# Attention value products in the first block regrouped from one head at a time to a pair of heads, with a new schedule in the score/transpose loop

A Trainium2 kernel in Tile, reviewed for correctness before it was run.

## The reference

~~~python
import math
import jax, jax.numpy as jnp
from jax import lax
import numpy as np
D_MODEL = 1024
BATCH = 1
SEQ = 256
DEPTH = 1
N_META = 16
BLOCK = 128
PAD_FRONT = BLOCK - N_META
N_HEADS = 8
QK_NOPE = 64
QK_ROPE = 32
V_DIM = 64
Q_LORA = 256
KV_LORA = 128
ROPE_THETA = 10000.0
ATTN_SCALE = (QK_NOPE + QK_ROPE) ** -0.5
ATTN_WIDTH = N_HEADS * V_DIM
CONV_DIM = 512
CONV_GROUPS = 8
CONV_W = 3
MIX_WIDTH = ATTN_WIDTH + CONV_DIM
IN_COLS = Q_LORA + KV_LORA + QK_ROPE + 3 * CONV_DIM
SPLITS = [Q_LORA, Q_LORA + KV_LORA, Q_LORA + KV_LORA + QK_ROPE,
          Q_LORA + KV_LORA + QK_ROPE + CONV_DIM, Q_LORA + KV_LORA + QK_ROPE + 2 * CONV_DIM]
N_GROUPS = 4
EXPERTS_PER_GROUP = 8
N_EXPERTS = N_GROUPS * EXPERTS_PER_GROUP
TOP_K = 2
D_FF = 256
EPS = 1e-6
NEG_INF = -1e30
def rms_norm(x, g):
    xf = x.astype(jnp.float32)
    y = xf * lax.rsqrt(jnp.mean(xf * xf, axis=-1, keepdims=True) + EPS)
    return (y * g.astype(jnp.float32)).astype(x.dtype)
def rope_angles(pos):
    inv_freq = 1.0 / (ROPE_THETA ** (jnp.arange(0, QK_ROPE, 2, dtype=jnp.float32) / QK_ROPE))
    ang = pos.astype(jnp.float32)[..., None] * inv_freq
    return jnp.cos(ang), jnp.sin(ang)
def apply_rope(x, cos, sin):
    xf = x.astype(jnp.float32)
    x1, x2 = jnp.split(xf, 2, axis=-1)
    return jnp.concatenate([x1 * cos - x2 * sin, x2 * cos + x1 * sin], axis=-1).astype(x.dtype)
def causal_block_attention(q_nope, q_rope, k_nope, k_rope, v):
    bsz, plen = q_nope.shape[0], q_nope.shape[1]
    nb = plen // BLOCK
    qn = q_nope.reshape(bsz, nb, BLOCK, N_HEADS, QK_NOPE).transpose(1, 0, 2, 3, 4)
    qr = q_rope.reshape(bsz, nb, BLOCK, N_HEADS, QK_ROPE).transpose(1, 0, 2, 3, 4)
    starts = jnp.arange(nb, dtype=jnp.int32) * BLOCK
    k_idx = jnp.arange(plen, dtype=jnp.int32)
    def one_block(args):
        qn_b, qr_b, s0 = args
        s = (jnp.einsum('bqhd,bkhd->bhqk', qn_b, k_nope, preferred_element_type=jnp.float32)
             + jnp.einsum('bqhr,bkr->bhqk', qr_b, k_rope, preferred_element_type=jnp.float32)) * ATTN_SCALE
        q_idx = s0 + jnp.arange(BLOCK, dtype=jnp.int32)
        mask = (k_idx[None, :] >= PAD_FRONT) & (k_idx[None, :] <= q_idx[:, None])
        s = jnp.where(mask[None, None], s, NEG_INF)
        p = jax.nn.softmax(s, axis=-1).astype(v.dtype)
        return jnp.einsum('bhqk,bkhd->bqhd', p, v)
    out = lax.map(one_block, (qn, qr, starts))
    return out.transpose(1, 0, 2, 3, 4).reshape(bsz, plen, N_HEADS * V_DIM)
def hybrid_mixer(h, cos, sin, w_in, q_norm, w_uq, kv_norm, w_ukv, conv_w,
                 attn_out_norm, conv_out_norm, w_out):
    bsz = h.shape[0]
    hp = jnp.pad(h, ((0, 0), (PAD_FRONT, 0), (0, 0)))
    plen = hp.shape[1]
    z = hp @ w_in
    c_q, c_kv, k_pe, gate_b, gate_c, x_in = jnp.split(z, SPLITS, axis=-1)
    q = (rms_norm(c_q, q_norm) @ w_uq).reshape(bsz, plen, N_HEADS, QK_NOPE + QK_ROPE)
    q_nope = q[..., :QK_NOPE]
    q_rope = apply_rope(q[..., QK_NOPE:], cos[:, :, None, :], sin[:, :, None, :])
    kv = (rms_norm(c_kv, kv_norm) @ w_ukv).reshape(bsz, plen, N_HEADS, QK_NOPE + V_DIM)
    k_nope, v = kv[..., :QK_NOPE], kv[..., QK_NOPE:]
    k_rope = apply_rope(k_pe, cos, sin)
    attn = causal_block_attention(q_nope, q_rope, k_nope, k_rope, v)
    u = gate_c * x_in
    u_pad = jnp.pad(u, ((0, 0), (CONV_W - 1, 0), (0, 0)))
    y = sum(conv_w[k] * u_pad[:, k:k + plen] for k in range(CONV_W))
    conv = gate_b * y
    merged = jnp.concatenate([rms_norm(attn[:, PAD_FRONT:], attn_out_norm),
                              rms_norm(conv[:, PAD_FRONT:], conv_out_norm)], axis=-1)
    return merged @ w_out
def hier_moe(h, w_group_router, b_group_router, w_expert_router, b_expert_router,
             w_gate, w_up, w_down, w_sh_gate, w_sh_up, w_sh_down):
    bsz, slen, d = h.shape
    t = h.reshape(-1, d)
    g_prob = jax.nn.softmax((t @ w_group_router).astype(jnp.float32) + b_group_router.astype(jnp.float32), axis=-1)
    g_w, g_idx = lax.top_k(g_prob, 1)
    e_logits = ((t @ w_expert_router).astype(jnp.float32) + b_expert_router.astype(jnp.float32))
    e_logits = e_logits.reshape(-1, N_GROUPS, EXPERTS_PER_GROUP)
    e_logits = jnp.take_along_axis(e_logits, g_idx[:, :, None], axis=1)[:, 0]
    e_prob = jax.nn.softmax(e_logits, axis=-1)
    e_w, e_idx = lax.top_k(e_prob, TOP_K)
    e_w = e_w / jnp.sum(e_w, axis=-1, keepdims=True)
    weights = g_w * e_w
    eid = g_idx * EXPERTS_PER_GROUP + e_idx
    combine = jnp.einsum('nk,nke->ne', weights,
                         jax.nn.one_hot(eid, N_EXPERTS, dtype=jnp.float32)).astype(t.dtype)
    a = jnp.einsum('nd,edf->nef', t, w_gate)
    b = jnp.einsum('nd,edf->nef', t, w_up)
    hid = jax.nn.silu(a) * b * combine[:, :, None]
    routed = jnp.einsum('nef,efd->nd', hid, w_down)
    shared = (jax.nn.silu(t @ w_sh_gate) * (t @ w_sh_up)) @ w_sh_down
    return (routed + shared).reshape(bsz, slen, d)
def first_inputs(seed: int = 0) -> dict:
    key = jax.random.key(seed)
    ks = jax.random.split(key, 32)
    f32 = jnp.float32
    def nrm(k, shape, fan_in):
        return jax.random.normal(k, shape, f32) * (fan_in ** -0.5)
    def gain(k, shape):
        return 1.0 + 0.05 * jax.random.normal(k, shape, f32)
    L = DEPTH
    return {
        "x": jax.random.normal(ks[0], (BATCH, SEQ, D_MODEL), f32),
        "positions": jnp.broadcast_to(jnp.arange(SEQ, dtype=jnp.int32), (BATCH, SEQ)),
        "meta_tokens": jax.random.normal(ks[1], (N_META, D_MODEL), f32),
        "pre_mix_norm": gain(ks[2], (L, D_MODEL)),
        "w_in": nrm(ks[3], (L, D_MODEL, IN_COLS), D_MODEL),
        "q_norm": gain(ks[4], (L, Q_LORA)),
        "w_uq": nrm(ks[5], (L, Q_LORA, N_HEADS * (QK_NOPE + QK_ROPE)), Q_LORA),
        "kv_norm": gain(ks[6], (L, KV_LORA)),
        "w_ukv": nrm(ks[7], (L, KV_LORA, N_HEADS * (QK_NOPE + V_DIM)), KV_LORA),
        "conv_w": nrm(ks[8], (L, CONV_W, CONV_DIM), CONV_W),
        "attn_out_norm": gain(ks[9], (L, ATTN_WIDTH)),
        "conv_out_norm": gain(ks[10], (L, CONV_DIM)),
        "w_out": nrm(ks[11], (L, MIX_WIDTH, D_MODEL), MIX_WIDTH),
        "post_mix_norm": gain(ks[12], (L, D_MODEL)),
        "pre_ffn_norm": gain(ks[13], (L, D_MODEL)),
        "w_group_router": nrm(ks[14], (L, D_MODEL, N_GROUPS), D_MODEL),
        "b_group_router": 0.01 * jax.random.normal(ks[15], (L, N_GROUPS), f32),
        "w_expert_router": nrm(ks[16], (L, D_MODEL, N_EXPERTS), D_MODEL),
        "b_expert_router": 0.01 * jax.random.normal(ks[17], (L, N_EXPERTS), f32),
        "w_gate": nrm(ks[18], (L, N_EXPERTS, D_MODEL, D_FF), D_MODEL),
        "w_up": nrm(ks[19], (L, N_EXPERTS, D_MODEL, D_FF), D_MODEL),
        "w_down": nrm(ks[20], (L, N_EXPERTS, D_FF, D_MODEL), D_FF),
        "w_sh_gate": nrm(ks[21], (L, D_MODEL, D_FF), D_MODEL),
        "w_sh_up": nrm(ks[22], (L, D_MODEL, D_FF), D_MODEL),
        "w_sh_down": nrm(ks[23], (L, D_FF, D_MODEL), D_FF),
        "post_ffn_norm": gain(ks[24], (L, D_MODEL)),
    }
def first_block(x, positions, meta_tokens, pre_mix_norm, w_in, q_norm, w_uq, kv_norm, w_ukv, conv_w,
              attn_out_norm, conv_out_norm, w_out, post_mix_norm, pre_ffn_norm,
              w_group_router, b_group_router, w_expert_router, b_expert_router,
              w_gate, w_up, w_down, w_sh_gate, w_sh_up, w_sh_down, post_ffn_norm):
    bsz = x.shape[0]
    meta = jnp.broadcast_to(meta_tokens[None].astype(x.dtype), (bsz, N_META, D_MODEL))
    h = jnp.concatenate([meta, x], axis=1)
    rope_pos = jnp.concatenate([
        jnp.zeros((bsz, PAD_FRONT), jnp.int32),
        jnp.broadcast_to(jnp.arange(N_META, dtype=jnp.int32), (bsz, N_META)),
        positions.astype(jnp.int32) + N_META], axis=1)
    cos, sin = rope_angles(rope_pos)
    for l in range(DEPTH):
        mix = hybrid_mixer(rms_norm(h, pre_mix_norm[l]), cos, sin, w_in[l], q_norm[l], w_uq[l],
                           kv_norm[l], w_ukv[l], conv_w[l], attn_out_norm[l], conv_out_norm[l], w_out[l])
        h = h + rms_norm(mix, post_mix_norm[l])
        ffn = hier_moe(rms_norm(h, pre_ffn_norm[l]), w_group_router[l], b_group_router[l],
                       w_expert_router[l], b_expert_router[l], w_gate[l], w_up[l], w_down[l],
                       w_sh_gate[l], w_sh_up[l], w_sh_down[l])
        h = h + rms_norm(ffn, post_ffn_norm[l])
    return h[:, N_META:]
LRU_WIDTH = D_MODEL
LRU_BLOCKS = 16
LRU_BLOCK_W = LRU_WIDTH // LRU_BLOCKS
LRU_C = 8.0
CONV_W_2 = 4
ATT_HEADS = 16
ATT_HEAD_DIM = 64
ATT_WIDTH = ATT_HEADS * ATT_HEAD_DIM
Q_BLOCK = 128
D_FF_2 = 4 * D_MODEL
PLE_DIM = 256
NORM_EPS = 1e-6
IN_SPLITS = [LRU_WIDTH, LRU_WIDTH, ATT_WIDTH, ATT_WIDTH, ATT_WIDTH, D_MODEL, D_MODEL]
IN_WIDTH = sum(IN_SPLITS)
def rmsnorm(x, g):
    x32 = x.astype(jnp.float32)
    y = x32 * lax.rsqrt(jnp.mean(x32 * x32, axis=-1, keepdims=True) + NORM_EPS)
    return (y * g.astype(jnp.float32)).astype(x.dtype)
def causal_depthwise_conv(x, w, b):
    S = x.shape[1]
    xp = jnp.pad(x, ((0, 0), (CONV_W_2 - 1, 0), (0, 0)))
    y = b
    for k in range(CONV_W_2):
        y = y + w[k] * xp[:, k:k + S]
    return y
def rg_lru(x, w_r, b_r, w_i, b_i, lam):
    B, S, W = x.shape
    xb = x.reshape(B, S, LRU_BLOCKS, LRU_BLOCK_W)
    r = jax.nn.sigmoid((jnp.einsum('bsnc,ncd->bsnd', xb, w_r).reshape(B, S, W) + b_r).astype(jnp.float32))
    i = jax.nn.sigmoid((jnp.einsum('bsnc,ncd->bsnd', xb, w_i).reshape(B, S, W) + b_i).astype(jnp.float32))
    log_a = -LRU_C * r * jax.nn.softplus(-lam.astype(jnp.float32))
    a = jnp.exp(log_a)
    mult = jnp.sqrt(-jnp.expm1(2.0 * log_a))
    u = mult * (i * x.astype(jnp.float32))
    def combine(left, right):
        a_l, u_l = left
        a_r, u_r = right
        return a_l * a_r, a_r * u_l + u_r
    _, h = lax.associative_scan(combine, (a, u), axis=1)
    return h.astype(x.dtype)
def stick_breaking_attention(q, k, v):
    B, H, S, Dh = q.shape
    n_blk = S // Q_BLOCK
    scale = Dh ** -0.5
    q_blocks = q.reshape(B, H, n_blk, Q_BLOCK, Dh).transpose(2, 0, 1, 3, 4)
    key_pos = jnp.arange(S)
    def one_block(args):
        q_blk, blk = args
        z = jnp.einsum('bhqd,bhkd->bhqk', q_blk, k).astype(jnp.float32) * scale
        q_pos = blk * Q_BLOCK + jnp.arange(Q_BLOCK)
        causal = key_pos[None, :] < q_pos[:, None]
        log_1m = jnp.where(causal, jax.nn.log_sigmoid(-z), 0.0)
        suffix = lax.cumsum(log_1m, axis=3, reverse=True) - log_1m
        att = jnp.where(causal, jnp.exp(jax.nn.log_sigmoid(z) + suffix), 0.0)
        return jnp.einsum('bhqk,bhkd->bhqd', att.astype(v.dtype), v)
    out = lax.map(one_block, (q_blocks, jnp.arange(n_blk)))
    return out.transpose(1, 2, 0, 3, 4).reshape(B, H, S, Dh)
def second_inputs(seed: int = 0) -> dict:
    key = jax.random.key(seed)
    ks = jax.random.split(key, 24)
    f32 = jnp.float32
    def nrm(k, shape, fan_in):
        return jax.random.normal(k, shape, f32) * (fan_in ** -0.5)
    def gain(k, shape):
        return 1.0 + 0.02 * jax.random.normal(k, shape, f32)
    u = jax.random.uniform(ks[10], (DEPTH, LRU_WIDTH), f32, 0.9, 0.999)
    a0 = u ** (1.0 / LRU_C)
    lam = jnp.log(a0) - jnp.log1p(-a0)
    return {
        'x': jax.random.normal(ks[0], (BATCH, SEQ, D_MODEL), f32),
        'p': jax.random.normal(ks[1], (DEPTH, BATCH, SEQ, PLE_DIM), f32),
        'norm_mix_g': gain(ks[2], (DEPTH, D_MODEL)),
        'w_in': nrm(ks[3], (DEPTH, D_MODEL, IN_WIDTH), D_MODEL),
        'conv_w': nrm(ks[4], (DEPTH, CONV_W_2, LRU_WIDTH), CONV_W_2),
        'conv_b': 0.02 * jax.random.normal(ks[5], (DEPTH, LRU_WIDTH), f32),
        'w_rgate': nrm(ks[6], (DEPTH, LRU_BLOCKS, LRU_BLOCK_W, LRU_BLOCK_W), LRU_BLOCK_W),
        'b_rgate': 0.02 * jax.random.normal(ks[7], (DEPTH, LRU_WIDTH), f32),
        'w_igate': nrm(ks[8], (DEPTH, LRU_BLOCKS, LRU_BLOCK_W, LRU_BLOCK_W), LRU_BLOCK_W),
        'b_igate': 0.02 * jax.random.normal(ks[9], (DEPTH, LRU_WIDTH), f32),
        'lru_lambda': lam,
        'w_br_lru': nrm(ks[11], (DEPTH, LRU_WIDTH, D_MODEL), LRU_WIDTH),
        'w_br_att': nrm(ks[12], (DEPTH, ATT_WIDTH, D_MODEL), ATT_WIDTH),
        'w_out': nrm(ks[13], (DEPTH, D_MODEL, D_MODEL), D_MODEL),
        'norm_mlp_g': gain(ks[14], (DEPTH, D_MODEL)),
        'w_mlp_up': nrm(ks[15], (DEPTH, D_MODEL, D_FF_2), D_MODEL),
        'w_mlp_down': nrm(ks[16], (DEPTH, D_FF_2, D_MODEL), D_FF_2),
        'norm_ple_g': gain(ks[17], (DEPTH, D_MODEL)),
        'w_ple_gate': nrm(ks[18], (DEPTH, D_MODEL, D_MODEL), D_MODEL),
        'w_ple': nrm(ks[19], (DEPTH, PLE_DIM, D_MODEL), PLE_DIM),
        'norm_final_g': gain(ks[20], (D_MODEL,)),
    }
def second_block(x, p, norm_mix_g, w_in, conv_w, conv_b, w_rgate, b_rgate, w_igate, b_igate,
              lru_lambda, w_br_lru, w_br_att, w_out, norm_mlp_g, w_mlp_up, w_mlp_down,
              norm_ple_g, w_ple_gate, w_ple, norm_final_g):
    B, S, _ = x.shape
    split_idx = [int(s) for s in np.cumsum(IN_SPLITS)[:-1]]
    for l in range(DEPTH):
        h = rmsnorm(x, norm_mix_g[l])
        proj = h @ w_in[l]
        u_x, u_g, q, k, v, g_lru, g_att = jnp.split(proj, split_idx, axis=-1)
        c = causal_depthwise_conv(u_x, conv_w[l], conv_b[l])
        y_lru = rg_lru(c, w_rgate[l], b_rgate[l], w_igate[l], b_igate[l], lru_lambda[l]) * jax.nn.gelu(u_g)
        to_heads = lambda t: t.reshape(B, S, ATT_HEADS, ATT_HEAD_DIM).transpose(0, 2, 1, 3)
        y_att = stick_breaking_attention(to_heads(q), to_heads(k), to_heads(v))
        y_att = y_att.transpose(0, 2, 1, 3).reshape(B, S, ATT_WIDTH)
        merged = jax.nn.sigmoid(g_lru) * (y_lru @ w_br_lru[l]) + jax.nn.sigmoid(g_att) * (y_att @ w_br_att[l])
        x = x + merged @ w_out[l]
        h2 = rmsnorm(x, norm_mlp_g[l])
        x = x + jnp.square(jax.nn.relu(h2 @ w_mlp_up[l])) @ w_mlp_down[l]
        h3 = rmsnorm(x, norm_ple_g[l])
        x = x + jax.nn.sigmoid(h3 @ w_ple_gate[l]) * (p[l] @ w_ple[l])
    return rmsnorm(x, norm_final_g)
def setup_inputs(seed=0):
    out = dict(first_inputs(seed))
    for name, value in second_inputs(seed + 1).items():
        if name != "x":
            out[name + "_2"] = value
    return out
def reference(
    x, positions, meta_tokens, pre_mix_norm, w_in, q_norm, w_uq, kv_norm, w_ukv, conv_w,
    attn_out_norm, conv_out_norm, w_out, post_mix_norm, pre_ffn_norm, w_group_router,
    b_group_router, w_expert_router, b_expert_router, w_gate, w_up, w_down, w_sh_gate, w_sh_up,
    w_sh_down, post_ffn_norm, p_2, norm_mix_g_2, w_in_2, conv_w_2, conv_b_2, w_rgate_2,
    b_rgate_2, w_igate_2, b_igate_2, lru_lambda_2, w_br_lru_2, w_br_att_2, w_out_2,
    norm_mlp_g_2, w_mlp_up_2, w_mlp_down_2, norm_ple_g_2, w_ple_gate_2, w_ple_2, norm_final_g_2,
):
    x = first_block(
        x, positions, meta_tokens, pre_mix_norm, w_in, q_norm, w_uq, kv_norm, w_ukv, conv_w,
        attn_out_norm, conv_out_norm, w_out, post_mix_norm, pre_ffn_norm, w_group_router,
        b_group_router, w_expert_router, b_expert_router, w_gate, w_up, w_down, w_sh_gate,
        w_sh_up, w_sh_down, post_ffn_norm,
    )
    return second_block(
        x, p_2, norm_mix_g_2, w_in_2, conv_w_2, conv_b_2, w_rgate_2, b_rgate_2, w_igate_2,
        b_igate_2, lru_lambda_2, w_br_lru_2, w_br_att_2, w_out_2, norm_mlp_g_2, w_mlp_up_2,
        w_mlp_down_2, norm_ple_g_2, w_ple_gate_2, w_ple_2, norm_final_g_2,
    )
_drawn_inputs = setup_inputs
def setup_inputs(seed=0):
    import zlib
    import numpy as np
    out = dict(_drawn_inputs(seed))
    spreads = {}
    factors = {'b_group_router': 4.257,
     'b_expert_router': 2.755,
     'norm_mix_g_2': 7.537,
     'conv_b_2': 3.743,
     'b_rgate_2': 31.076,
     'b_igate_2': 23.48,
     'norm_mlp_g_2': 16.132,
     'norm_ple_g_2': 200.0,
     'norm_final_g_2': 22.251,
     'p_2': 8.426,
     'w_ple_gate_2': 18.304,
     'w_ple_2': 8.485}
    for name, (base, spread) in spreads.items():
        noise = np.random.default_rng([zlib.crc32(name.encode()), seed]).standard_normal(out[name].shape)
        drawn = base * np.exp(spread * noise) if base else spread * noise
        out[name] = __import__('jax').numpy.asarray(drawn.astype(out[name].dtype))
    for name, factor in factors.items():
        out[name] = (out[name] * factor).astype(out[name].dtype)
    return out
~~~

## The kernel before

This version passed the check below.

Parts that the change does not touch are left out, as marked.

~~~python
from contextlib import ExitStack
from itertools import chain as chain_iter, zip_longest
import concourse.bass as bass
import concourse.tile as tile
from concourse import mybir
F32 = mybir.dt.float32
F32R = mybir.dt.float32r
BF16 = mybir.dt.bfloat16
I32 = mybir.dt.int32
ACTF = mybir.ActivationFunctionType
ALU = mybir.AluOpType
AX = mybir.AxisListType
PSUM = bass.MemoryType.PSUM
EPS = 1e-6
NEG = -1e30
T = 256
D = 1024
NM = 16
TP = T + NM
C = 32
NE = 128 // C
NG = 32 // NE
def body(tc, I, out):
# ... lines 24 to 27 left out
    const = ctx.enter_context(tc.tile_pool(name="const", bufs=1))
    small = ctx.enter_context(tc.tile_pool(name="small", bufs=4))
    w_a = ctx.enter_context(tc.tile_pool(name="w_a", bufs=5))
    psum = ctx.enter_context(tc.tile_pool(name="psum", bufs=8, space=PSUM))
    def bank(name="ps"):
        return psum.tile([128, 512], F32, tag="ps", name=name)
    def mm3(o, l, r, start, stop, skip=False):
        pe.matmul(o, lhsT=l[0], rhs=r[0], start=start, stop=False, skip_group_check=skip)
        pe.matmul(o, lhsT=l[0], rhs=r[1], start=False, stop=False, skip_group_check=skip)
        pe.matmul(o, lhsT=l[1], rhs=r[0], start=False, stop=stop, skip_group_check=skip)
    def mm24(o, l, r, rows=False):
        ks = ((0, 0), (0, 1), (1, 0))
# ... lines 40 to 42 left out
    ident = const.tile([128, 128], F32, name="ident")
    identb = const.tile([128, 128], BF16, name="identb")
    maskb = const.tile([128, 128], BF16, name="maskb")
    ltb = const.tile([128, 128], BF16, name="ltb")
    onesb = const.tile([128, 128], BF16, name="onesb")
    ramp = const.tile([128, 32], F32, name="ramp")
    slot1 = const.tile([128, C], F32, name="slot1")
    qmask = const.tile([128, NE], F32, name="qmask")
    ones_n = {n: const.tile([128, 1], F32, name=f"ones{n}") for n in (128, 256, 512, D)}
    xres = const.tile([128, 2, D], F32, name="xres")
    gains = const.tile([8, 128], F32, name="gains")
    gfT = const.tile([128, 8], F32, name="gfT")
    rb = const.tile([128, 36], F32, name="rb")
    vT2 = const.tile([128, 96], F32, name="vT2")
    cpl = const.tile([128, 2, 8], F32, name="cpl")
# ... lines 58 to 75 left out
    def rsqrt_steps(ms, eng=dve):
        p, n = ms.shape
        t = small.tile([p, 4 * n], F32, tag=f"rs{p}_{n}", name="rs")
        x, y, h, q = [t[:, k * n:k * n + n] for k in range(4)]
        def steps():
# ... lines 81 to 86 left out
            for _ in range(3):
                yield
                if eng is dve:
                    for k in range(n):
                        c = slice(k, k + 1)
                        dve.scalar_tensor_tensor(q[:, c], y[:, c], y[:, c], x[:, c], op0=ALU.mult, op1=ALU.mult)
                else:
# ... lines 94 to 108 left out
    def gain():
        r = []
        for hf in range(2):
            ps = bank("gain")
            for c in range(4):
                pe.matmul(ps[:, 128 * c:128 * c + 128], lhsT=ident[0:8, 4 * hf + c:4 * hf + c + 1].to_broadcast([8, 128]),
                          rhs=gains, start=True, stop=True)
            r.append(ps)
        return r
    class Weights:
        def __init__(self, pools, hlpool, ahead=2):
            self.pools, self.hlpool, self.ahead = pools, hlpool, ahead
            self.n, self.todo, self.done, self.los, self.eng = 0, [], [], [], dve
        def slot(self):
            pl = self.pools[self.n % len(self.pools)]
            self.n += 1
            return pl.tile([128, 2048], F32, tag="w", name="w")
        def add(self, src, pattern=None, **kw):
            def split(hl):
                hl = [h.rearrange(pattern, **kw) if pattern else h for h in hl]
                return hl, [copy_hi(hl[0], hl[1], src, None, self.eng)]
            self.todo.append(split)
        def cols(self, ap, n=256):
            w = self.slot().rearrange("p (c f) -> p c f", c=8)
# ... lines 133 to 145 left out
        def split(self):
            t = self.hlpool.tile([128, 2, 1024], F32R, tag="hl", name="hl", bufs=3)
            hl, los = self.todo.pop(0)([t[:, 0, :], t[:, 1, :]])
            self.done.append(hl)
            self.los += los
        def flush(self):
            for f in self.los:
                f()
            self.los = []
        def next(self, flush=True):
            while self.todo and len(self.done) <= self.ahead:
                self.split()
            if flush:
                self.flush()
            return self.done.pop(0)
        def prepare(self, n):
            while self.todo and len(self.done) < n:
                self.split()
            self.flush()
    class Late:
        def __init__(self):
            self.q = []
        def add(self, f, delay=1):
            self.q.append((delay, f))
        def step(self):
            q, self.q = self.q, []
            for d, f in q:
                if d > 1:
                    self.q.append((d - 1, f))
                    continue
                g = f() if callable(f) else f
                if g is not None and next(g, self) is not self:
                    self.q.append((1, g))
        def drain(self):
            while self.q:
                self.step()
    def copy_hi(hi, lo, src, g=None, eng=dve):
        if g is None:
            act.copy(hi, src)
# ... lines 185 to 187 left out
    def copy2(hi, lo, src, g=None, eng=dve):
        copy_hi(hi, lo, src, g, eng)()
    def times_gain(dst, ps, c0):
        k = dst.shape[1]
        dve.tensor_tensor(dst, ps.rearrange("p (c t) -> p c t", c=k),
                          gfT[:, c0:c0 + k].unsqueeze(2).to_broadcast(list(dst.shape)), op=ALU.mult)
    def phase1(pk, pe_, pq, pc, ph, pa, pools, w_g, w_i):
        W = Weights(pools, ph, 2)
        def s4(name):
            return pa.tile([128, D], F32, tag="s4", name=name, bufs=1)
        def fs(name):
            return pq.tile([128, TP], F32, tag="fsq", name=name, bufs=5)
        def k8(name, p=96):
            return pk.tile([p, 8, TP], F32, tag="k8", name=name, bufs=2)
        idle = pa.tile([128, 128], BF16, name="idle")
# ... lines 203 to 213 left out
        xn = w_i.tile([128, 2 * D], F32, tag="w", name="xn").rearrange("p (i d) -> p i d", i=2)
# ... lines 215 to 227 left out
        rp = pa.tile([128, 2], F32, name="rp")
# ... lines 229 to 235 left out
        vT = pa.tile([128, 23], F32, name="vT")
        def conv_tiles(hf):
            tiles = []
            for c0 in (928, 1440, 416):
                w = W.slot().rearrange("p (c f) -> p c f", c=8)
                c1 = c0 + 256 * hf
                nc.sync.dma_start(w, w_in[:, c1:c1 + 256].rearrange("(c p) f -> p c f", p=128))
                tiles.append(w)
            return tiles
        def conv_piece(w, j):
# ... lines 246 to 251 left out
        def split_ukv(hl):
            return hl, [copy_hi(*[h.rearrange("p (s h f) -> p s h f", s=2, h=8)[:, k] for h in hl],
                                w_ukv[:, 0:1024].rearrange("p (h s f) -> p s h f", h=8, s=2)[:, k])
                        for k in range(2)]
        conv_piece(ct[2], 0)
        W.todo.append(split_ukv)
        w_uq = W.slot()
        nc.sync.dma_start(w_uq[:, 0:1536].rearrange("p (c f) -> p c f", c=2),
                          I["w_uq"][0].rearrange("(c p) f -> p c f", p=128))
        def split_uq(hl, c):
            src = w_uq[:, 0:1536].rearrange("p (c h f) -> p c h f", c=2, h=8)[:, c]
            los = [copy_hi(*[h[:, d0:d0 + 8 * w_].rearrange("p (h f) -> p h f", h=8) for h in hl],
                           src[:, :, s0:s0 + w_], None, pool if c and d0 == 0 else dve) for d0, w_, s0 in ((0, 64, 0), (512, 32, 64))]
            los += [copy_hi(*[h[:, 768:1024].rearrange("p (h s f) -> p h s f", h=8, s=2)[:, :, k, :] for h in hl],
                            src[:, :, 80 - 16 * k:96 - 16 * k], None, pool if c else dve) for k in range(2)]
            return hl, los
        for c in range(2):
            W.todo.append(lambda hl, c=c: split_uq(hl, c))
        vrow2 = fs("vrow2")[0:96, 0:128]
        nc.sync.dma_start(vrow2[0:32, :], I["conv_w_2"][0].rearrange("k (c p) -> (k c) p", p=128))
# ... lines 272 to 284 left out
        rw = pa.tile([128, 8, 36], F32, name="rw")
# ... lines 286 to 290 left out
        def vectors(row, n, dst):
            ps = bank("vT")
            pe.transpose(ps[:, 0:n], row, ident[0:n, 0:n])
            act.copy(dst, ps[:, 0:n])
        hnT = [pa.tile([128, 8, TP], F32R, tag="hnT", name=f"hnT{k}", bufs=2) for k in range(2)]
        ss = small.tile([128, 3], F32, tag="ss3", name="ss3", bufs=1)
        pool.memset(ss, 1.0)
        tmp2 = k8("tmp2", 128).rearrange("p h t -> p (h t)")
        blks = ((xn[:, 0, :], 128, NM), (xn[:, 1, :], 128, NM + 128), (xm, NM, 0))
        def square(j):
            src, p, _ = blks[j]
            act.activation(tmp[0:p, D:2 * D], src, ACTF.Square, scale=1.0 / 32, accum_out=ss[0:p, j:j + 1])
# ... lines 303 to 305 left out
        gT = pa.tile([128, 8], F32, name="gT")
# ... lines 307 to 318 left out
        W.prepare(3)
        square(2)
        gpost = s4("gpost")
        nc.sync.dma_start(gpost, I["post_mix_norm"][0].partition_broadcast(128))
# ... lines 323 to 331 left out
        sinT = pk.tile([128, TP], F32, name="sinT")
        cosT = pk.tile([128, TP], F32, name="cosT")
# ... lines 334 to 338 left out
        class TokenSums:
            def __init__(self, n, last, toks, beside=None):
                self.n, self.last, self.toks, self.beside = n, last, toks, beside
                self.sq = {}
            def square(self, j, src):
                self.sq[j] = fs("fsq")[:, 0:src.shape[-1]]
                act.activation(self.sq[j], src, ACTF.Square)
            def sum(self, j):
                if j == 0:
                    self.ps = self.beside.ps[:, 4:8] if self.beside else bank("psn")
                for k, (t0, w) in enumerate(self.toks):
                    pe.matmul(self.ps[0:w, k:k + 1], lhsT=self.sq[j][:, t0:t0 + w], rhs=ones_n[self.n],
                              start=j == 0 and k == 0 and not self.beside, stop=j == self.last, skip_group_check=True)
                del self.sq[j]
            def means(self, r0):
                nt = len(self.toks)
                ms = small.tile([128, nt], F32, tag=f"ms{nt}", name="ms")
# ... lines 356 to 372 left out
        TOKS = ((NM, 128), (NM + 128, 128), (0, NM))
# ... lines 374 to 379 left out
        mrg = [pc.tile([128, 2, 4, T], F32R, name=f"mrg{k}") for k in range(2)]
        rb2 = pe_.tile([128, TP], F32, name="rb2")
# ... lines 382 to 388 left out
        def conv_branch():
            for blk in range(4):
                pgc = bank("pgc")[:, 0:258]
                piece(14, 258, pgc)
                gc = pe_.tile([128, 258], F32, tag="gc", name="gc", bufs=2)
# ... lines 394 to 397 left out
                if blk:
                    ncv.sum(blk - 1)
                y = pe_.tile([128, T], F32, tag="cy", name="cy", bufs=2)
                def taps(gc=gc, p=pxi, y=y, blk=blk):
                    dve.tensor_tensor(gc, gc, p, op=ALU.mult)
                    pool.tensor_scalar(y, gc[:, 0:T], vT[:, blk:blk + 1], None, op0=ALU.mult)
                late.add(taps)
                yield
                pgb = bank("pgb")[:, 0:T]
                piece(NM, T, pgb)
                def gate(gc=gc, y=y, p=pgb, blk=blk):
                    for k in range(1, 3):
                        dve.scalar_tensor_tensor(y, gc[:, k:T + k], vT[:, 4 * k + blk:4 * k + blk + 1], y,
                                                 op0=ALU.mult, op1=ALU.add)
                    dve.tensor_tensor(y, y, p, op=ALU.mult)
                    ncv.square(blk, y)
                    lo = copy_hi(mrg[0][:, 0, blk, :], mrg[0][:, 1, blk, :], y, vT[:, 15 + blk:16 + blk])
                    yield
                    lo()
# ... lines 417 to 424 left out
        proj(W.next(), 0, TP, pckv, True)
        vectors(vrow, 23, vT)
        square(0)
        nkv.square(0, pckv)
        ckv = [pk.tile([128, TP], F32R, name=f"ckv{k}") for k in range(2)]
        copy2(*ckv, pckv, vT[:, 14:15])
        pkpe = bank("pkpe")[:, 0:TP]
        proj(W.next(), 0, TP, pkpe)
        square(1)
        r0 = pa.tile([128, 3], F32, name="r0")
        dve.tensor_copy(r0, rsqrt(ss))
        cq = pk.tile([128, 2, 2, T], F32R, tag="cq", name="cq")
        for j in range(2):
            pcq = bank("pcq")[:, 0:T]
            proj(W.next(), NM, T, pcq)
            if j == 1:
                rbT = spread(r0)
            nq.square(j, pcq)
            copy2(cq[:, 0, j, :], cq[:, 1, j, :], pcq, vT[:, 12 + j:13 + j])
            if j == 0:
                nkv.sum(0)
        constants2()
        fkv = pa.tile([128, 3], F32, name="fkv")
# ... lines 448 to 460 left out
        fill()
        nq.sum(0)
        nq.sum(1)
        mq = nq.means(r0[:, 0:2])
        fbp = spread(fkv)
        fb = pe_.tile([128, TP], F32, name="fb")
# ... lines 467 to 476 left out
        for j in range(4):
            ps = bank("pk")[:, 0:TP]
            mm3(ps, [u[:, 128 * j:128 * j + 128] for u in ukv], ckv, True, True)
            for k in range(2):
                hs = slice(64 * k, 64 * k + 64)
                dve.tensor_tensor(kT[0:64, 2 * j + k, :], ps[hs, :], fb[hs, :], op=ALU.mult)
        v = pe_.tile([128, 3, 512], F32, name="v")
        pv = [bank("pv") for _ in TOKS]
# ... lines 485 to 490 left out
        fq = pa.tile([128, 2], F32, name="fq")
        nq.factor(r0[:, 0:2], fq, pool, mq)
        fqn = pa.tile([128, 2], F32, name="fqn")
# ... lines 494 to 501 left out
            ps = bank("pq")[:, 0:T]
            for c in range(2):
                mm3(ps, [u[:, col:col + 128] for u in uq[c]], [cq[:, k, c, :] for k in range(2)],
                    c == 0, c == 1)
            return ps
        for j in range(2):
            a = uqmm(512 + 128 * j)
            b = uqmm(768 + 128 * j)
            q1, q2 = fs("q1")[:, 0:T], fs("q2")[:, 0:T]
            dve.tensor_tensor(q1, a, cosT[:, NM:TP], op=ALU.mult)
            dve.tensor_tensor(q2, b, sinT[:, NM:TP], op=ALU.mult)
            for h in range(4):
                hs = slice(32 * h, 32 * h + 32)
                (pool if h % 2 else dve).tensor_tensor(qT[64:96, 4 * j + h, :], q1[hs, :], q2[hs, :], op=ALU.add)
            for i in range(2):
                ps = uqmm(128 * (2 * j + i))
                act.copy(qT[0:64, 4 * j + 2 * i, :], ps[0:64, :])
                act.copy(qT[0:64, 4 * j + 2 * i + 1, :], ps[64:128, :])
            if j == 0:
                dve.tensor_copy(kT[64:96, 0:6, :], t1.unsqueeze(1).to_broadcast([32, 6, TP]))
        natt = TokenSums(512, 3, ((0, 128), (128, 128)), ncv)
        prs, pts, pso, los = {}, {}, {}, []
        def scores(h):
            sc = []
            mx = small.tile([128, 2], F32, tag="mx", name="mx")
            pb = bank("sc")
            for i in range(2):
                nk = 144 + 128 * i
                ps = pb[:, 144 * i:144 * i + nk]
                pe.matmul(ps, lhsT=qT[:, h, 128 * i:128 * i + 128], rhs=kT[:, h, 0:nk], start=True, stop=False)
                pe.matmul(ps[:, nk - 128:nk], lhsT=identb, rhs=maskb, start=False, stop=True)
                sc.append(ps)
            for i in range(2):
                dve.reduce_max(mx[:, i:i + 1], sc[i], axis=AX.X)
            nb = small.tile([128, 2], F32, tag="nb", name="nb")
            dve.tensor_tensor(nb, mx, fqn, op=ALU.mult)
            sm = small.tile([128, 2], F32, tag="sm", name="sm")
            pr = pe_.tile([128, 2, TP], F32, tag="pr", name="pr", bufs=2)
            for i in range(2):
                nk = 144 + 128 * i
                act.activation(pr[:, i, 0:nk], sc[i], ACTF.Exp, bias=nb[:, i:i + 1], scale=fq[:, i:i + 1],
                               accum_out=sm[:, i:i + 1])
            dve.reciprocal(sm, sm)
            for i in range(2):
                nk = 144 + 128 * i
                dve.tensor_scalar(pr[:, i, 0:nk], pr[:, i, 0:nk], sm[:, i:i + 1], None, op0=ALU.mult)
            prs[h] = pr
        def turn(h):
            pr = prs.pop(h)
            p1, p2 = bank("pta"), bank("ptb")
            for i in range(2):
                pe.transpose(p1[:, 128 * i:128 * i + 128], pr[:, i, 16:144], ident)
                pe.transpose(p2[0:16, 128 * i:128 * i + 128], pr[:, i, 0:16], ident)
            pe.transpose(p1[:, 256:384], pr[:, 1, 144:272], ident)
            pta = pe_.tile([128, 384], F32, tag="pta", name="pta", bufs=2)
            ptm = pe_.tile([16, T], F32, tag="ptm", name="ptm", bufs=2)
            act.copy(pta, p1[:, 0:384])
            act.copy(ptm, p2[0:16, 0:T])
            pts[h] = pta, ptm
        def values(h):
            pta, ptm = pts.pop(h)
            while los:
                los.pop()()
            if h % 2 == 0:
                if h >= 2:
                    natt.sum(h // 2 - 1)
                pso[0] = bank("pso")
            hp = 64 * (h % 2)
            vs = slice(64 * h, 64 * h + 64)
            o = pso[0][hp:hp + 64, 0:T]
            pe.matmul(o, lhsT=v[:, 0, vs], rhs=pta[:, 0:256], start=True, stop=False)
            pe.matmul(o[:, 128:256], lhsT=v[:, 1, vs], rhs=pta[:, 256:384], start=False, stop=False)
            pe.matmul(o, lhsT=v[0:16, 2, vs], rhs=ptm, start=False, stop=True)
            if h % 2 == 1:
                j = h // 2
                los.append(copy_hi(mrg[1][:, 0, j, :], mrg[1][:, 1, j, :], pso[0][:, 0:T], vT[:, 19 + j:20 + j]))
                natt.square(j, pso[0][:, 0:T])
        for s in range(9):
            if s < 8:
                scores(s)
            fill()
            if 0 <= s - 1 < 8:
                turn(s - 1)
            if 0 <= s - 2 < 8:
                values(s - 2)
        late.drain()
        def out_mm(half, n, w, ps, i, hf):
            mm3(ps[i][hf], [mrg[half][:, k, n, 128 * i:128 * i + 128] for k in range(2)],
                [a[:, 512 * hf:512 * hf + 512] for a in w], n == 0, n == 3)
        def four():
            return [[bank("pm") for _ in range(2)] for _ in range(2)]
        hsl = [slice(512 * hf, 512 * hf + 512) for hf in range(2)]
        pc = four()
        fc = pa.tile([128, 2], F32, name="fc")
        fa = pa.tile([128, 2], F32, name="fa")
        mix, my = [pa.tile([128, 8, TP], F32, tag="hnT", name=nm, bufs=2).rearrange("p c t -> p (c t)")[:, 0:2 * D]
                   .rearrange("p (i d) -> p i d", i=2) for nm in ("mix", "my")]
        for n in range(4):
            w = W.next()
            for i in range(2):
                for hf in range(2):
                    out_mm(0, n, w, pc, i, hf)
            if n == 0:
                values(7)
                los.pop()()
                ncv.sum(3)
                ncv.factor(r0[:, 0:2], fc, pool)
        natt.sum(3)
        pm = four()
        for n in range(2):
            w = W.next()
            for i in range(2):
                for hf in range(2):
                    out_mm(1, n, w, pm, i, hf)
                    if n == 0:
                        act.activation(mix[:, i, 512 * hf:512 * hf + 512], pc[i][hf], ACTF.Copy, scale=fc[:, i:i + 1])
            if n == 0:
                natt.factor(None, fa, pool)
        def to_features(ps, src, i, rhs, first):
            v = src[:, i, :].rearrange("t (c p) -> t c p", c=8)
            for c in range(8):
                pe.matmul(ps[i][c // 4][:, 128 * (c % 4):128 * (c % 4) + 128], lhsT=v[:, c, :], rhs=rhs,
                          start=first and c % 4 == 0, stop=not first and c % 4 == 3, skip_group_check=True)
        hn2T = w_g.tile([128, 2048], F32, tag="w", name="hn2T").rearrange("p (c t) -> p c t", c=8)
        ss = small.tile([128, 2, 2], F32, tag="ss4", name="ss4", bufs=2)
        ss2 = small.tile([128, 2, 2], F32, tag="ss4", name="ss4", bufs=2)
        xps = [None, None]
        ys = [None, None]
        dg = [pa.tile([128, 128], F32, name=f"dg{i}") for i in range(2)]
        def chain(i):
            st = small.tile([128, 1], F32, tag="st", name="st")
# ... lines 633 to 653 left out
        def factor():
            m = small.tile([128, 2], F32, tag="mr", name="mr", bufs=1)
# ... lines 656 to 698 left out
    def moe(px, pools, hn2T, lgp, r, w_b):
        W = Weights(pools, None)
        def xcol(ps, b, i):
            return ps[b % 4][:, 256 * (b // 4) + 128 * i:256 * (b // 4) + 128 * i + 128]
        def half(name, dt=F32):
            return px.tile([128, 512], dt, tag="half", name=name, bufs=1)
# ... lines 705 to 728 left out
        nc.sync.dma_start(shd, I["w_sh_down"][0].rearrange("(c p) f -> p c f", c=2))
        groups.append(load_group(1))
        psh = [[bank("psh")[:, 0:T] for _ in range(2)] for _ in range(2)]
        def shared_up(k, j, c0=0, c1=8):
# ... lines 733 to 736 left out
        def st(n, name):
            return px.tile([128, 2, n], F32, tag=f"st{n}", name=name, bufs=6)
# ... lines 739 to 764 left out
        gm, gk, geq, ge, ohg = px.tile([128, 2], F32, name="gm"), px.tile([128, 2], F32, name="gk"), st(4, "geq"), \
# ... lines 766 to 782 left out
        ohb = px.tile([128, 2, 32], BF16, name="ohb")
# ... lines 784 to 788 left out
        e2 = px.tile([128, 2], F32, name="e2")
        dve.tensor_tensor(m2, m2, m1, op=ALU.subtract)
        act.activation(m2, m2, ACTF.Exp)
        rk = px.tile([128, 2, 32], F32, name="rk")
        dve.scalar_tensor_tensor(rk, rkp, 1.0, ohb, op0=ALU.add, op1=ALU.mult)
        def dispatch(g):
            S = px.tile([128, 2, 128], F32, tag="S", name="S", bufs=1)
            es = slice(NE * g, NE * g + NE)
            dve.tensor_tensor(S.rearrange("p i (e c) -> p i e c", e=NE),
                              rk[:, :, es].unsqueeze(3).to_broadcast([128, 2, NE, C]),
                              slot1.unsqueeze(1).unsqueeze(1).to_broadcast([128, 2, NE, C]), op=ALU.is_equal)
            return S
        def gather(S):
            xg = px.tile([128, 8, 128], F32, tag="xg", name="xg", bufs=1)
# ... lines 803 to 815 left out
        S = dispatch(0)
        xg = gather_all(S)
        gw = px.tile([128, 2], F32, name="gw")
        w1 = px.tile([128, 2], F32, name="w1")
# ... lines 820 to 827 left out
        cw = px.tile([128, 2, 32], F32, name="cw")
# ... lines 829 to 832 left out
        cwo = px.tile([128, 2, 32], F32, name="cwo")
# ... lines 834 to 836 left out
        def slots(S):
# ... lines 838 to 845 left out
            ST = px.tile([128, T], F32 if g < NG - 1 else F32R, tag="ST", name="ST", bufs=1)
            act.copy(ST, ps[:, 0:T])
            cs = small.tile([128, NE + 2], F32, tag="cws", name="cws")
# ... lines 849 to 860 left out
        def x_features(k):
            xps.append(bank("xT"))
            for b in (k, k + 4):
                pe.matmul(xcol(xps, b, 1), lhsT=xnat[:, 1, 128 * b:128 * b + 128], rhs=ident,
                          start=b < 4, stop=False, skip_group_check=True)
        def hidden(pg, pu, cs, rs, hid):
            act.activation(hid, pg, ACTF.Silu, scale=rs)
            dve.scalar_tensor_tensor(hid, pu, cs, hid, op0=ALU.mult, op1=ALU.mult)
        def to_rows(hid):
# ... lines 870 to 873 left out
            hidT = px.tile([128, 2, 128], F32, tag="hidT", name="hidT", bufs=1)
            act.copy(hidT, ps)
            return hidT
        def gemm2(wd, hidT, a, b):
            ps = bank("py")[:, 0:b - a]
            cs = slice(a, b)
            for c in range(2):
                for j in range(NE):
# ... lines 882 to 886 left out
        def scatter(ST, y, a, b):
            for k, part in enumerate(y):
                for i in range(2):
                    pe.matmul(acc(i, a, b), lhsT=ST[:, 128 * i:128 * i + 128], rhs=part, start=False,
                              stop=k == len(y) - 1, skip_group_check=True)
        def shared_rest():
            shared_up(0, 1, 2)
# ... lines 894 to 897 left out
            rT = px.tile([128, T], F32, tag="S", name="rT", bufs=1)
            act.copy(rT, ps)
            for j in range(2):
                shared_up(1, j)
            hs = half("hs").rearrange("p (c t) -> p c t", c=2)
            for j in range(2):
                dve.tensor_tensor(hs[:, j, :], psh[0][j], rT, op=ALU.mult)
                act.activation(hs[:, j, :], hs[:, j, :], ACTF.Silu)
                dve.tensor_tensor(hs[:, j, :], hs[:, j, :], rT, op=ALU.mult)
                dve.tensor_tensor(hs[:, j, :], hs[:, j, :], psh[1][j], op=ALU.mult)
            return hs
        def shared_down(hs):
            for i in range(2):
                for hf in range(2):
                    for c in range(2):
                        pe.matmul(yacc[i][hf], lhsT=hs[:, c, 128 * i:128 * i + 128],
                                  rhs=shd[:, c, 512 * hf:512 * hf + 512], start=c == 0, stop=c == 1)
        def decay():
            lt = px.tile([128, 8, 8], F32, tag="hidT", name="lt", bufs=1)
# ... lines 917 to 939 left out
        rmi = px.tile([1, 1], I32, name="rmi")
        def most():
            rmx = px.tile([128, 1], F32, name="rmx")
# ... lines 943 to 946 left out
        def beyond():
            n_max = nc.values_load(rmi, min_val=0, max_val=T)
            with tc.If(n_max > C):
                with tc.For_i(0, 32, 1) as e:
                    hb = half("hb").rearrange("p (f i t) -> p f i t", f=2, i=2)
                    for fh in range(2):
                        hid = px.tile([128, 256], F32, tag="S", name="hid", bufs=1)
                        for k, nm in enumerate(("w_gate", "w_up")):
                            w = px.tile([128, 8, 128], F32, tag="xg", name="bw", bufs=1)
                            nc.sync.dma_start(w, I[nm][0][bass.ds(e, 1)].rearrange(
                                "e (p c) f -> (e p) c f", c=8)[:, :, 128 * fh:128 * fh + 128])
                            for i in range(2):
                                po = bank("bps")[:, 0:128]
                                for c0 in range(0, 8, 2):
# ... lines 961 to 963 left out
                                    hc = px.tile([128, 2, 128], F32, tag="hidT", name="hc", bufs=1)
# ... lines 965 to 977 left out
                    for fh in range(2):
                        w = px.tile([128, D], F32, tag="xg", name="bw", bufs=1)
                        nc.sync.dma_start(w, I["w_down"][0][bass.ds(e, 1), 128 * fh:128 * fh + 128, :].rearrange(
                            "e p f -> (e p) f"))
                        for i in range(2):
                            for hf in range(2):
                                pe.matmul(yacc[i][hf], lhsT=hb[:, fh, i, :], rhs=w[:, 512 * hf:512 * hf + 512],
                                          start=False, stop=fh == 1, skip_group_check=True)
                    tmp = px.tile([128, 2, 32], F32, tag="ST", name="roll", bufs=1)
                    dve.tensor_copy(tmp[:, :, 0:31], cwo[:, :, 1:32])
# ... lines 988 to 995 left out
        for g in range(NG):
            up, wd = groups[g]
            last = g == NG - 1
            if last:
                xnat = w_b.tile([128, 2 * D], F32, tag="w", name="xnat").rearrange("p (i d) -> p i d", i=2)
# ... lines 1001 to 1014 left out
            if not last:
                if g:
                    S = dispatch(g + 1)
# ... lines 1018 to 1023 left out
            if g == 0:
                most()
                hs = shared_rest()
                hid = px.tile([128, 256], F32, tag="S", name="hid", bufs=1)
                hidden(pg, pu, cs, rs, hid)
                hidT = to_rows(hid)
                yacc = [[bank("yacc") for _ in range(2)] for _ in range(2)]
                shared_down(hs)
            else:
                hid = half("hid")[:, 0:256]
# ... lines 1034 to 1044 left out
            if g == 0:
# ... lines 1046 to 1049 left out
                S = dispatch(1)
# ... lines 1051 to 1054 left out
        ylo = px.tile([128, 512], F32R, tag="xg", name="ylo", bufs=1)
        ss = small.tile([128, 2, 3], F32, tag="ss6", name="ss6", bufs=1)
# ... lines 1057 to 1060 left out
        def finish(k, ps):
            a, b = cuts[k]
            cs = slice(a, b)
            y = [half("yhi", F32R)[:, 0:b - a], ylo[:, 0:b - a]]
            copy2(*y, ps)
# ... lines 1066 to 1071 left out
        for k in range(3):
            if k < 2:
                ps.append(gemm2(wd, hidT, *cuts[k + 1]))
            finish(k, ps[k])
            if k:
# ... lines 1077 to 1080 left out
        dg = px.tile([128, 128], F32, tag="S", name="dg", bufs=1)
        ys, steps = [], []
        for i in (1, 0):
            m = small.tile([128, 1], F32, tag="st", name="st")
            dve.reduce_sum(m, ss[:, i, :], axis=AX.X)
            y_, k = rsqrt_steps(m)
            ys.append(y_)
            steps.append(k)
            for _ in range(2 + i):
                next(k)
# ... lines 1091 to 1096 left out
        for c in range(2):
            gained(2, 1 - c)
            cs = slice(256 * c, 256 * c + 256)
            dve.scalar_tensor_tensor(hv[:, :, cs], hv[:, :, cs], ys[1], xv[:, :, cs], op0=ALU.mult, op1=ALU.add)
        for b in (0, 4, 1, 5, 2, 6, 3, 7):
            pe.matmul(xcol(xps, b, 1), lhsT=hn[:, 1, 128 * b:128 * b + 128], rhs=dg,
                      start=False, stop=b >= 4, skip_group_check=True)
        for b in (0, 4, 1, 5, 2, 6, 3, 7):
            pe.transpose(xcol(xps, b, 0), hn[:, 0, 128 * b:128 * b + 128], ident)
        return xps
    def block2(px, xps):
        W = Weights([w_a], px)
# ... lines 1109 to 1115 left out
        gates = [px.tile([128, 8, 128], F32, name=f"gate{k}") for k in range(2)]
        pt = px.tile([128, 2, 256], F32, name="pt")
        maskT = px.tile([128, 128], BF16, name="maskT")
        negtri = px.tile([128, 128], F32R, name="negtri")
        negone = px.tile([128, 128], F32R, name="negone")
        def h4(name, dt=F32):
            return px.tile([128, 4, T], dt, tag="h4", name=name, bufs=20)
        def sm(name):
            return px.tile([128, T], F32, tag="sm", name=name, bufs=8)
        class Big:
# ... lines 1126 to 1133 left out
            def __call__(self, c):
                return self.half(c // 4)[:, c % 4, :]
        vT = vT2
        xT = xres.rearrange("p i (c t) -> p (i c) t", t=T)
        def acc4(name):
            t = [bank(name) for _ in range(4)]
            return lambda b: t[b % 4][:, T * (b // 4):T * (b // 4) + T]
        class Norm:
            def __init__(self):
                self.t = []
            def square(self, src, t=None, keep=False):
                sq = sm("sq") if t is None else t
                act.activation(sq, src, ACTF.Square)
                if keep or not self.t:
                    self.t.append(sq)
                else:
                    pool.tensor_tensor(self.t[0], self.t[0], sq, op=ALU.add)
            def sum(self):
                self.ps = bank("st")
                sq = [a for t in self.t for a in ([t] if len(t.shape) == 2 else [t[:, k, :] for k in range(2)])]
                for k, a in enumerate(sq):
                    for i in range(2):
                        pe.matmul(self.ps[:, i:i + 1], lhsT=a[:, 128 * i:128 * i + 128], rhs=ones_n[D],
                                  start=k == 0 and i == 0, stop=k == len(sq) - 1, skip_group_check=True)
            def factor(self):
                self.r = rsqrt(self.ps[:, 0:2])
            def spread(self):
# ... lines 1161 to 1164 left out
                self.rT = px.tile([128, T], F32, tag="rT", name="rT", bufs=2)
# ... lines 1166 to 1185 left out
        for b in range(8):
            copy2(hT[0](b), hT[1](b), xps[b % 4][:, T * (b // 4):T * (b // 4) + T], vT[:, 64 + b:65 + b])
        for w in gates:
            pool.memset(w, 0.0)
# ... lines 1190 to 1212 left out
        def mix_norm():
            for k in range(4):
                ps = xps[k].rearrange("p (h t) -> p h t", h=2)
                nm.square(ps, px.tile([128, 2, T], F32, tag="o", name="sq2", bufs=4))
# ... lines 1217 to 1219 left out
            yield
            nm.sum()
            nm.factor()
            yield
            nm.spread()
        cx = Big("cx")
        us = [px.tile([128, 3 + T], F32, name=f"ux{k}") for k in range(2)]
        for u in us:
            pool.memset(u[:, 0:3], 0.0)
        def f_ux(b, ps):
            u = us[b % 2]
            dve.tensor_tensor(u[:, 3:], ps, nm.rT, op=ALU.mult)
            c = cx(b)
            act.activation(c, u[:, 0:T], ACTF.Identity, scale=vT[:, b:b + 1], bias=vT[:, 32 + b:33 + b])
            d = sm("d")
            pool.tensor_scalar(d, u[:, 3:3 + T], vT[:, 24 + b:25 + b], None, op0=ALU.mult)
            yield
            for k in range(1, 3):
                dve.scalar_tensor_tensor(c, u[:, k:k + T], vT[:, 8 * k + b:8 * k + b + 1], c,
                                         op0=ALU.mult, op1=ALU.add)
            pool.tensor_tensor(c, c, d, op=ALU.add)
# ... lines 1241 to 1323 left out
        def att_z(b):
# ... lines 1325 to 1333 left out
            for e in range(2):
                ab = px.tile([128, 384], F32, tag="ab", name="ab", bufs=3)
# ... lines 1336 to 1339 left out
                hi = px.tile([128, 384], F32R, tag="sp", name="sp", bufs=4)
                lo = px.tile([128, 512], F32R, tag="o", name="splo", bufs=4)[:, 0:384]
# ... lines 1342 to 1345 left out
        def att_sum(b):
            z, sp = zs.pop(b), sps.pop(b)
            ats[b] = []
            for e in range(2):
# ... lines 1350 to 1354 left out
                at = px.tile([128, 384], F32, tag="at", name="at", bufs=4)
# ... lines 1356 to 1474 left out
        for b in range(8):
# ... lines 1476 to 1481 left out
            if b % 2:
                nm3.square(xT[:, b - 1:b + 1, :], px.tile([128, 2, T], F32, tag="o", name="sq2", bufs=4), b == 7)
# ... lines 1484 to 1523 left out
        for hf in range(2):
            for i in range(2):
                o = px.tile([128, 2, T], F32, tag="o", name="o", bufs=4).rearrange("p a t -> p (a t)")
# ... lines 1527 to 1531 left out
    with tc.tile_pool(name="w_h", bufs=1) as w_h, tc.tile_pool(name="w_g", bufs=1) as w_g, \
            tc.tile_pool(name="w_b", bufs=2) as w_b, tc.tile_pool(name="w_i", bufs=2) as w_i:
        with ExitStack() as st:
            ps = [st.enter_context(tc.tile_pool(name=nm, bufs=1, reuse_waits="tile"))
                  for nm in ("pk", "pe", "ps", "pc", "ph", "pa")]
            hn2T, lgp, r = phase1(*ps, [w_a] * 5 + [w_g, w_h, w_a, w_b, w_b, w_a, w_a, w_g, w_h], w_g, w_i)
        with ExitStack() as st:
            w_c = [st.enter_context(tc.tile_pool(name=f"w_c{k}", bufs=1, reuse_waits="tile")) for k in range(14)]
            pmoe = st.enter_context(tc.tile_pool(name="pm", bufs=1, reuse_waits="tile"))
# ... lines 1541 to 1543 left out
    with tc.tile_pool(name="p2", bufs=1, reuse_waits="tile") as p2:
        block2(p2, xps)
    ctx.close()
_INS = ['x', 'positions', 'meta_tokens', 'pre_mix_norm', 'w_in', 'q_norm', 'w_uq', 'kv_norm', 'w_ukv', 'conv_w',
# ... lines 1548 to 1558 left out
def kernel(**inputs):
# ... lines 1560 to 1568 left out
    for name, a in given.items():
        arrays[f"in_{name}_dram"] = a
        aps[name] = nc.dram_tensor(f"in_{name}_dram", a.shape, _mybir.dt.from_np(a.dtype),
                                   kind="ExternalInput").ap()
    out = nc.dram_tensor("out_0_dram", (1, T, D), F32, kind="ExternalOutput").ap()
# ... lines 1574 to 1578 left out
~~~

## The change

The probability-times-value matmuls of the first block's attention are issued for two heads together. Both heads of a pair write the two 64-partition halves of one PSUM bank. The three matmuls of each head are interleaved with those of its partner, so that neighbouring matmuls use different column halves of the array. The pair runs before the next transpose in trips 3, 5 and 7, and the last pair still fills in behind the first output-projection step.

~~~diff
--- before.py
+++ after.py
@@ -519,9 +519,9 @@
                 act.copy(qT[0:64, 4 * j + 2 * i + 1, :], ps[64:128, :])
             if j == 0:
                 dve.tensor_copy(kT[64:96, 0:6, :], t1.unsqueeze(1).to_broadcast([32, 6, TP]))
         natt = TokenSums(512, 3, ((0, 128), (128, 128)), ncv)
-        prs, pts, pso, los = {}, {}, {}, []
+        prs, pts, los = {}, {}, []
         def scores(h):
             sc = []
             mx = small.tile([128, 2], F32, tag="mx", name="mx")
             pb = bank("sc")
@@ -557,34 +557,33 @@
             ptm = pe_.tile([16, T], F32, tag="ptm", name="ptm", bufs=2)
             act.copy(pta, p1[:, 0:384])
             act.copy(ptm, p2[0:16, 0:T])
             pts[h] = pta, ptm
-        def values(h):
-            pta, ptm = pts.pop(h)
+        def values(j):
             while los:
                 los.pop()()
-            if h % 2 == 0:
-                if h >= 2:
-                    natt.sum(h // 2 - 1)
-                pso[0] = bank("pso")
-            hp = 64 * (h % 2)
-            vs = slice(64 * h, 64 * h + 64)
-            o = pso[0][hp:hp + 64, 0:T]
-            pe.matmul(o, lhsT=v[:, 0, vs], rhs=pta[:, 0:256], start=True, stop=False)
-            pe.matmul(o[:, 128:256], lhsT=v[:, 1, vs], rhs=pta[:, 256:384], start=False, stop=False)
-            pe.matmul(o, lhsT=v[0:16, 2, vs], rhs=ptm, start=False, stop=True)
-            if h % 2 == 1:
-                j = h // 2
-                los.append(copy_hi(mrg[1][:, 0, j, :], mrg[1][:, 1, j, :], pso[0][:, 0:T], vT[:, 19 + j:20 + j]))
-                natt.square(j, pso[0][:, 0:T])
+            if j:
+                natt.sum(j - 1)
+            o = bank("pso")[:, 0:T]
+            hs = [(slice(64 * e, 64 * e + 64), slice(64 * (2 * j + e), 64 * (2 * j + e) + 64), *pts.pop(2 * j + e))
+                  for e in range(2)]
+            mm = dict(skip_group_check=True)
+            for ps, vs, pta, ptm in hs:
+                pe.matmul(o[ps, :], lhsT=v[:, 0, vs], rhs=pta[:, 0:256], start=True, stop=False, **mm)
+            for ps, vs, pta, ptm in hs:
+                pe.matmul(o[ps, 128:256], lhsT=v[:, 1, vs], rhs=pta[:, 256:384], start=False, stop=False, **mm)
+            for ps, vs, pta, ptm in hs:
+                pe.matmul(o[ps, :], lhsT=v[0:16, 2, vs], rhs=ptm, start=False, stop=True, **mm)
+            los.append(copy_hi(mrg[1][:, 0, j, :], mrg[1][:, 1, j, :], o, vT[:, 19 + j:20 + j]))
+            natt.square(j, o)
         for s in range(9):
             if s < 8:
                 scores(s)
             fill()
+            if s in (3, 5, 7):
+                values((s - 3) // 2)
             if 0 <= s - 1 < 8:
                 turn(s - 1)
-            if 0 <= s - 2 < 8:
-                values(s - 2)
         late.drain()
         def out_mm(half, n, w, ps, i, hf):
             mm3(ps[i][hf], [mrg[half][:, k, n, 128 * i:128 * i + 128] for k in range(2)],
                 [a[:, 512 * hf:512 * hf + 512] for a in w], n == 0, n == 3)
@@ -601,9 +600,9 @@
             for i in range(2):
                 for hf in range(2):
                     out_mm(0, n, w, pc, i, hf)
             if n == 0:
-                values(7)
+                values(3)
                 los.pop()()
                 ncv.sum(3)
                 ncv.factor(r0[:, 0:2], fc, pool)
         natt.sum(3)
~~~

## The check

The check is the build for the chip, then a run in the instruction-level simulator with its race detector on. The run must end, and the outputs must be finite and agree with the reference within bounds. The ways it can end:

A. it passes
B. a data race: two accesses to the same memory (SBUF, PSUM or DRAM) that nothing orders, a PSUM bank conflict among them
C. a semaphore race: a wait that different increments can meet, or an increment or clear that is not ordered with a wait and can change what the wait sees
D. deadlock or hang: instructions wait on each other for ever, whether the build finds the cycle, the simulator stops, or the run times out
E. NaN or inf turns up in an output or on the way
F. wrong values: finite, but they differ from the reference by more than the check allows
G. a read of memory that was never written or still holds another tile's data, or an access out of bounds
H. the build refuses the kernel: no space, an operand or instruction that the hardware rules do not allow, or a check of the builder such as low-precision accumulation
I. the chip stops the program with an error

## The review, before the run

**Interleaved accumulation in one bank (least trust).** Each `pso` bank now holds two open groups: `o[0:64]` and `o[64:128]`, both with `start=True`, then two `start=False` rounds.
- If the second `start` cleared the first head's written-bits, head 0's later matmuls would overwrite columns 0:256 and the values would be wrong.
- The Trainium skill's "PSUM — Partial Sum Buffer" says a start clears the bank only on the 32-partition quadrants it writes, and that groups in different quadrants are independent.
- M is 64 at partition 0 or 64, so the quadrants are {0,1} and {2,3}, with no rounding overlap.
- The first round writes all 256 columns of each half. The second adds to 128:256 and the third to 0:256, so no column accumulates onto stale data.
- `skip_group_check=True` is on all six matmuls, so the group check does not object to two open groups.
- Per-head accumulation order is unchanged, so the numerics are the same.

**Array tiles.** The K=16 matmuls use rows from partition 0 in both halves, and the two heads differ only in column tile. Different row tiles never meet in this bank. Operand positions and dtypes are those of the old code.

**Which heads are ready.** `turn(s-1)` runs in trips 1 to 8.
- Trip 3 calls `values(0)`, which pops 0 and 1 (turned in trips 1 and 2).
- Trip 5 pops 2 and 3; trip 7 pops 4 and 5.
- `values(3)` after the loop pops 6 and 7 (trips 7 and 8).
- Every key exists and is popped once.

**`pta`/`ptm`, bufs=2.** Both slots are full when trip 3 begins. `values` now precedes `turn`, so `turn(2)` takes its slot after the readers of `pta` 0 and 1 in code order. Trip 4 takes the other slot. Trips 5 and 7 repeat this. At the end 6 and 7 occupy both slots. With the old order of `turn` before `values`, a third tile would have been needed; the move avoids that.

**`pr`, bufs=2.** `scores(s)` needs the slot of `pr` s-2, freed by `turn(s-2)` in an earlier trip. This is unchanged.

**PSUM slots, 8.** `pso(j)` lives until its low-part copy, emitted at the start of `values(j+1)` before the new `bank("pso")`.
- That copy's data come from the high copy and the finished matmuls, not from a later bank.
- In trips 3, 5 and 7 `pso` is first written before `p1` and `p2`. The copies out of `p1` and `p2` wait for `pta` slots, which wait for `values`, whose bank is earlier in the order. No cycle forms.
- At the tail, `pso(2)` is now held past the loop: `ncv.ps` 1, `pso(2)` 1, `pc` 4, `pso(3)` 1, which is seven.
- `pm` then gets banks as `pso` and `pc` are evacuated, as before.

**`fsq`, bufs=5.** `natt.square(j)` now lives until `values(j+1)`, one trip longer. At the tail `ncv` 3, `natt` 2 and `natt` 3 are the most that can be alive. `natt.sum(2)` is issued before `natt.square(3)`. In the loop one `natt` square stands beside at most two `ncv` squares.

**Sums.** `natt.sum(0)`, `(1)` and `(2)` run in `values(1)`, `(2)` and `(3)`; `natt.sum(3)` stays where it was. Each index is summed once after its square. `self.beside.ps` exists, because the first use moves from trip 4 to trip 5, further behind `ncv.sum(0)`.

**`los` and `mrg[1]`.** One entry is appended per pair and popped at the next pair. The last is popped by `los.pop()()` after `values(3)`. All four `mrg[1]` blocks get both parts before `out_mm(1, ...)`.

**Concurrent readers of `pso`.** ScalarE reads it for the high copy and the square, VectorE for the low copy. Tile orders same-bank accesses, and these readers are the same as before.

**Python scope.** `ps`, `hs` and `mm` are local to `values`. `pso` has no remaining use in the code shown.

Chances: A 92%, B 1%, C 0.5%, D 2.5%, E 0.5%, F 2%, G 0.5%, H 0.8%, I 0.2%.

Forecast: A.

## The result

The version passed the check. It also gave the right result on a Trainium2 chip.

## Which parts matter

Each of these was run through the same check:

- the change without its part at lines 523 to 523 (from `prs, pts, pso, los = {}, {}, {}, []`) of the kernel before: passed the check

## Why

**Two open groups in one bank.** This is the riskiest place. `o = bank("pso")[:, 0:T]` now has both heads' groups open together: each head issues a `start=True` matmul before either issues its second.

The Trainium skill's "PSUM — Partial Sum Buffer" says a start clears the written-bits of the whole bank, but only on the 32-partition quadrants the matmul writes. The halves come from `slice(64 * e, 64 * e + 64)`, so head 0 owns quadrants 0 and 1 and head 1 owns quadrants 2 and 3. Neither start reaches the other's bits.

Within a half, the first round writes columns 0:256. The second adds to 128:256, and the third adds to 0:256. No later matmul meets a clear bit or stale data, and each head's order of addition is the old one.

The slip here would be to put the two heads in different columns of the same partitions with the same flags. The second start would clear the first head's bits, and that head's next matmuls would replace its partial sums, giving finite wrong values (not run).

**Which heads are ready.** `turn(s - 1)` fills `pts`, and `values(j)` pops heads 2j and 2j+1.
- Trip 3 pops 0 and 1, turned in trips 1 and 2.
- Trip 5 pops 2 and 3, and trip 7 pops 4 and 5.
- `values(3)` pops 6 and 7 after the loop.

With trips 2, 4 and 6 in the list and `(s - 2) // 2` as the pair, trip 2 would ask for head 1 before `turn(1)` had run, and the dictionary pop would fail while the kernel was being built (not run).

**`pta` and `ptm` with `bufs=2`.** A pair keeps both slots full until its matmuls have read them. In trips 3, 5 and 7 `values((s - 3) // 2)` stands before `turn(s - 1)`, so the readers that free the slots come earlier in code than the write that needs one. With the two calls the other way round, the third tile's write would precede those readers. Whether reordering of ready work would still resolve that is not shown (not run).

**PSUM slots.** The old code held `pso` for pair j from trip 2j+2 to trip 2j+4. The new code holds it from trip 2j+3 to trip 2j+5, so within the loop the length is unchanged. The low-part copy of the previous pair is emitted by `los.pop()()` before the new bank is asked for. After the loop the long-lived tiles are the `ncv` sums, `pso` of pair 2, four `pc` banks and `pso` of pair 3: seven of eight.

**Sums.** `natt.sum(j - 1)` runs in the next pair's call, and `natt.sum(3)` stays where it was, so each square is summed once. `natt` writes into the `ncv` bank without a start of its own. Its first use moves from trip 4 to trip 5, still after the `ncv` sum that opens that bank.

**What the runs settle.** The full change passed. It also passed with `prs, pts, pso, los = {}, {}, {}, []` left as it was, so that line is only cleanup: nothing reads the dictionary any more. No run separates the interleaving from the new schedule. None shows how close the slots come to running out, or whether the kernel became faster.

## On a chip

A simulator pass alone would leave open whether the silicon keeps the two halves' written-bits apart. The skill's PSUM page reports the quadrant rule as measured on trn2, and this version's chip run gave the right result. Nothing shown gives the time on the chip.

## The review in hindsight

The forecast was right. The deciding step was to work out the clearing of written-bits by quadrant: "M is 64 at partition 0 or 64, so the quadrants are {0,1} and {2,3}, with no rounding overlap." That closed the main hazard the interleaving adds, and the review then checked that no column adds onto stale data.

The second useful step was to pair every `pts.pop` with its `turn` trip, and to see that moving `values` before `turn` puts the reads that free the two `pta` slots ahead of the next write in code order. Its claim that the old order "would have needed" a third tile goes further than any run shows.

One part was thinner than it looked. The PSUM count gives numbers only for the tail. For the loop it argues from order, without the banks taken inside `fill()`, whose definition is left out above. A comparison with the old code would have supported it, though the shift by a trip changes which `fill()` banks stand beside it: `pso` is held for two trips in both versions, shifted by one, so the loop does not hold that bank longer than the version that passed.

## What to carry to other kernels

When matmul groups that ran one after another, each with a `start=True` of its own, are interleaved in one PSUM bank, check that each group owns whole 32-partition quadrants. A start clears the bits of the bank on every quadrant it writes, and disjoint columns alone do not protect an open group. When a consumer is batched over several producers, recount the slots of the tiles it holds and put the freeing reads before the next write in code order. Compare how long each tile is held with the version that passed.
